# A change to a kernel

A Trainium2 kernel in raw Bass. Each change is traced through the code before it is run; then its result is given, and at the end why.

## The inputs

From the reference program:

~~~python
D_MODEL = 1024
BATCH = 1
SEQ = 1024
DEPTH = 2
N_EVEN = (DEPTH + 1) // 2
N_ODD = DEPTH // 2
N_DIR = 2
EPS = 1e-6
CONV_W = 4
SSD_WIDTH = D_MODEL
SSD_HEADDIM = 64
SSD_HEADS = SSD_WIDTH // SSD_HEADDIM
SSD_GROUPS = 4
SSD_HPG = SSD_HEADS // SSD_GROUPS
SSD_STATE = 128
SSD_XBC = SSD_WIDTH + 2 * SSD_GROUPS * SSD_STATE
SSD_CHUNK = 64
LRU_WIDTH = D_MODEL
LRU_BLOCKS = 16
LRU_BLOCK = LRU_WIDTH // LRU_BLOCKS
LRU_C = 8.0
CONV_CH = SSD_XBC + LRU_WIDTH
EVEN_IN = CONV_CH + SSD_WIDTH + LRU_WIDTH + N_DIR * SSD_HEADS
EVEN_MIX = SSD_WIDTH + LRU_WIDTH
HGRN_WIDTH = D_MODEL
HGRN_HEADDIM = 128
HGRN_HEADS = HGRN_WIDTH // HGRN_HEADDIM
HGRN_CHUNK = 32
HGRN_SCALE = HGRN_HEADDIM ** -0.5
ODD_IN = 5 * HGRN_WIDTH
D_FF = 4 * D_MODEL
kernel_name = 'hybrid_ssd_rglru_hgrn2_encoder'
~~~

The reference program's inputs, by name, type and shape:

~~~text
x: float32 [1, 1024, 1024]
even_w_in: float32 [1, 1024, 5152]
even_conv_w: float32 [1, 4, 3072]
even_conv_b: float32 [1, 3072]
ssd_a_log: float32 [1, 2, 16]
ssd_dt_bias: float32 [1, 2, 16]
ssd_d: float32 [1, 16]
ssd_norm_w: float32 [1, 1024]
lru_w_a: float32 [1, 2, 16, 64, 64]
lru_b_a: float32 [1, 2, 1024]
lru_w_x: float32 [1, 2, 16, 64, 64]
lru_b_x: float32 [1, 2, 1024]
lru_lambda: float32 [1, 2, 1024]
even_w_out: float32 [1, 2048, 1024]
odd_w_in: float32 [1, 1024, 5120]
hgrn_lb_logits: float32 [2, 1024]
hgrn_norm_w: float32 [1, 1024]
odd_w_out: float32 [1, 1024, 1024]
norm_mix: float32 [2, 1024]
norm_mlp: float32 [2, 1024]
mlp_w1: float32 [2, 1024, 4096]
mlp_w2: float32 [2, 4096, 1024]
norm_final: float32 [1024]
~~~

## The kernel

This version passes the check below. Parts that the changes do not touch are left out, as marked.

~~~python
import numpy as np
from contextlib import ExitStack, contextmanager
import concourse.bass as bass
from concourse import mybir
F32 = mybir.dt.float32
U32 = mybir.dt.uint32
F32R = mybir.dt.float32r
ACT = mybir.ActivationFunctionType
ALU = mybir.AluOpType
P = 128
S = 1024
D = 1024
KT = D // P
HALF = 512
NH = S // HALF
EPS = 1e-6
FF = 4 * D
@contextmanager
def phase(nc, tag):
    sems = []
    with ExitStack() as ctx:
        def sb(name, shape, dt=F32):
            return ctx.enter_context(nc.sbuf_tensor(f"{tag}_{name}", shape, dt))
        def sem(name):
            sems.append(nc.alloc_semaphore(f"{tag}_{name}"))
            return sems[-1]
        yield ctx, sb, sem
    nc.clear_and_free_semaphores(sems)
    nc.all_engine_barrier(sem_only=True)
class Gemm:
    def __init__(self, c, sb, sem, psum):
        self.raw = [sb(f"w_raw{s}", [P, KT * P], F32) for s in range(2)]
        self.hi = [sb(f"w_hi{s}", [P, KT, P], F32R) for s in range(2)]
        self.lo = [sb(f"w_lo{s}", [P, KT, P], F32R) for s in range(2)]
        self.psum = psum
        self.zero = c["zero"]
        self.raw_full = [sem(f"w_raw_full{s}") for s in range(2)]
        self.hi_done = sem("w_hi_done")
        self.w_ready = [sem(f"w_ready{s}") for s in range(2)]
        self.tile_done = [sem(f"tile_done{s}") for s in range(2)]
        self.psum_free = [sem(f"psum_free{s}") for s in range(2)]
    def load(self, sp, w, first, pairs, single=False):
        for s in range(2):
            sp.dma_start(self.raw[s][:], w[first + s]).then_inc(self.raw_full[s], 16)
        if pairs > 1:
            with sp.Fori(1, pairs) as i:
                for s in range(2):
                    sp.wait_ge(self.w_ready[s], i)
                    sp.dma_start(self.raw[s][:], w[2 * i + (first + s)]).then_inc(self.raw_full[s], 16)
        if single:
            sp.wait_ge(self.w_ready[0], pairs)
            sp.dma_start(self.raw[0][:], w[first + 2 * pairs]).then_inc(self.raw_full[0], 16)
    def split_slot(self, pool, i, s):
        hi = self.hi[s][:].rearrange("p k n -> p (k n)")
        lo = self.lo[s][:].rearrange("p k n -> p (k n)")
# ... lines 56 to 59 left out
    def split(self, pool, pairs, single=False):
        for s in range(2):
            self.split_slot(pool, 0, s)
        if pairs > 1:
            with pool.Fori(1, pairs) as i:
                for s in range(2):
                    pool.wait_ge(self.tile_done[s], i)
                    self.split_slot(pool, i, s)
        if single:
            pool.wait_ge(self.tile_done[0], pairs)
            self.split_slot(pool, pairs, 0)
    def tile(self, pe, i, s, act_hi, act_lo, before_k=None):
        pe.wait_ge(self.w_ready[s], i + 1)
        pe.wait_ge(self.psum_free[s], i + 1)
        for k in range(KT):
            if before_k is not None:
                before_k(k)
            for part, (w, a) in enumerate(((self.hi, act_hi), (self.hi, act_lo), (self.lo, act_hi))):
                for h in range(NH):
# ... lines 79 to 139 stand in the diff
    return ap.rearrange("p (h n) -> p h n", h=NH)
def setup_phase(nc, io, c):
    with phase(nc, "su") as (ctx, sb, sem):
        lam = sb("lam", [P, 2, KT])
        loaded, a_done, v_done = sem("loaded"), sem("act"), sem("dve")
        logit = sb("logit", [P, 2, KT])
        alog = sb("alog", [P, 32])
# ... lines 147 to 153 stand in the diff
        @block.sync
        def _(sp):
            for dst, src in loads:
                sp.dma_start(dst, src).then_inc(loaded, 16)
            sp.wait_ge(loaded, one)
# ... lines 159 to 162 left out
        def _(act):
            act.wait_ge(loaded, one)
            chain.act(act, a_done)
            act.activation(c["a_exp"][:], alog[:], ACT.Exp).then_inc(a_done, 1)
            act.wait_ge(v_done, 1)
            act.activation(c["lb_e"][:], c["lb_d"][:], ACT.Tanh, scale=0.5).then_inc(a_done, 1)
# ... lines 169 to 185 left out
class Softplus:
    def __init__(self, z, tmp, out, sign):
        self.z, self.tmp, self.out, self.sign = z, tmp, out, sign
# ... lines 189 to 223 left out
        block = ctx.enter_context(nc.Block())
# ... lines 225 to 243 left out
        def _(pool):
            g.split(pool, NP_)
# ... lines 246 to 326 left out
        up, acc, sc = ([sb(f"{n}{s}", [P, S + 4 if n == "up" else S]) for s in range(2)] for n in ("up", "acc", "sc"))
# ... lines 328 to 330 left out
        block = ctx.enter_context(nc.Block())
# ... lines 332 to 367 left out
        def _(pool):
            g.split(pool, XZ + BC, single=True)
# ... lines 370 to 446 left out
HH = HEADS // 2
CW = HH * HD
def ssd_coef_phase(nc, c, dt_t, co, psum):
    with phase(nc, "cf") as (ctx, sb, sem):
        W = CH * 2 * HEADS
        z, tmp, da = sb("z", [P, W]), [sb(f"tmp{j}", [P, W]) for j in range(3)], co["da"]
        tr, a_done, v_done, sums, exps = sem("tr"), sem("act"), sem("dve"), sem("sums"), sem("exps")
        flat = lambda t: t[:].rearrange("p c h -> p (c h)")
        sp_ = Softplus(z[:], tmp, flat(co["dt"]), 1.0)
        block = ctx.enter_context(nc.Block())
# ... lines 457 to 471 left out
        def _(act):
            act.wait_ge(tr, 1)
            act.activation(z[:], psum[0][:, 0, 0:W], ACT.Copy).then_inc(a_done, 1)
            act.wait_ge(a_done, 1)
            sp_.act(act, a_done, 1)
            act.wait_ge(sums, 1)
            for out, src in (("w", psum[1][:, 0, 0:W]), ("e", psum[1][:, 1, 0:W]), ("tot", psum[2][:, 0, 0:W])):
                act.activation(flat(co[out]), src, ACT.Exp).then_inc(exps, 1)
        @block.vector
        def _(dve):
            n = sp_.dve(dve, a_done, v_done, 3, 0)
            dve.scalar_tensor_tensor(out=da[:], in0=co["dt"][:], scalar=-1.0,
                                     in1=c["a_exp"][:].unsqueeze(1).to_broadcast([P, CH, 2 * HEADS]),
                                     op0=ALU.mult, op1=ALU.mult).then_inc(v_done, 1000 - n)
            dve.wait_ge(exps, 3)
            dve.tensor_tensor(co["cw"][:], co["dt"][:], co["w"][:], ALU.mult)
# ... lines 488 to 490 left out
        full = [sem(f"full{q}") for q in range(2)]
        xw_done, s_done, decayed, h_done = sem("xw_done"), sem("s_done"), sem("decayed"), sem("h_done")
        LAST = CH - 1
        block = ctx.enter_context(nc.Block())
# ... lines 495 to 498 left out
        def _(sp):
            def load(cc, q):
                sp.dma_start(bt[q][:], io["bt_d"][cc]).then_inc(full[q], 16)
                sp.dma_start(xs[q][:], io["xs_d"][cc]).then_inc(full[q], 16)
            load(LAST, 0)
            load(LAST - 1, 1)
            for j in range(2, LAST):
                sp.wait_ge(s_done, j - 1)
                load(LAST - j, j % 2)
        @block.gpsimd
        def _(pool):
            def step(j, q, i):
                pool.wait_ge(full[q], i * 32 + 32)
                pool.tensor_tensor(xw[q][:].rearrange("p (h d) -> p h d", h=HEADS),
                                   xs[q][:].rearrange("p (h d) -> p h d", h=HEADS),
                                   co["cw"][:, LAST - j, HEADS:].unsqueeze(2)
                                   .to_broadcast([P, HEADS, HD]), ALU.mult).then_inc(xw_done, 1)
            steps(pool, step)
        @block.tensor
        def _(pe):
            def step(j, q, i):
                pe.wait_ge(xw_done, j + 1)
                pe.wait_ge(h_done, j + 1)
                for gg in range(G):
                    mm = pe.matmul(psum[q][:, gg // 2, (gg % 2) * 256:(gg % 2) * 256 + 256],
                                   bt[q][:, gg * N_ST:(gg + 1) * N_ST], xw[q][:, gg * 256:(gg + 1) * 256],
                                   start=True, stop=True)
                mm.then_inc(s_done, 1)
            steps(pe, step)
# ... lines 528 to 548 left out
        xf, xb, xw, dx, y, y2 = (two(n, [P, CW]) for n in ("xf", "xb", "xw", "dx", "y", "y2"))
# ... lines 550 to 552 left out
        full = [sem(f"full{q}") for q in range(4)]
# ... lines 554 to 558 left out
        block = ctx.enter_context(nc.Block())
# ... lines 560 to 583 left out
            def load(i, m):
                h, c_ = m % 2, 2 * i + m // 2
                t = bass.ds(c_ * P, P)
                for dst, src in ((bc[m][:], io["b_d"][2 * h:2 * h + 2, :, t].rearrange("g p t -> p g t")),
                                 (cc_[m][:], io["c_d"][2 * h:2 * h + 2, :, t].rearrange("g p t -> p g t")),
                                 (xs[m][:], io["xs_d"][c_][:, h * CW:(h + 1) * CW]),
                                 (bt[m][:], io["bt_d"][c_][:, h * 256:(h + 1) * 256]),
                                 (z[m][:], io["z_d"][4 * h:4 * h + 4, :, t].rearrange("k p t -> p k t"))):
                    sp.dma_start(dst, src).then_inc(full[m], 16)
# ... lines 593 to 604 left out
                pool.tensor_tensor(rb[h][:], c["m_li"][:].unsqueeze(1).to_broadcast([P, HH, P]),
                                   coef("da", 1, i, m).to_broadcast([P, HH, P]), ALU.mult).then_inc(rb_ok[h], 1)
# ... lines 607 to 610 left out
                pool.tensor_tensor(heads(dx[h][:]), heads(xs[m][:]), c["d_skip"][:, h * HH:(h + 1) * HH].unsqueeze(2)
                                   .to_broadcast([P, HH, HD]), ALU.mult).then_inc(dx_ok[h], 1)
# ... lines 613 to 669 left out
        def _(act):
            for s in range(2):
                act.sem_inc(exp_ok[s], 1)
            def front(i, m):
                h, c_ = m % 2, 2 * i + m // 2
                act.wait_ge(seg[h], c_ + 1)
                act.wait_ge(back[h], c_ + 1)
                act.activation(ex[h][:].rearrange("p (g h) t -> p g (h t)", g=2), psum[0][:], ACT.Exp)\
                   .then_inc(exp_ok[h], 1)
            pipeline(act, front, none, none)
# ... lines 680 to 689 left out
                dve.tensor_tensor(rf[h][:], c["m_ui"][:].unsqueeze(1).to_broadcast([P, HH, P]),
                                  coef("da", 0, i, m).to_broadcast([P, HH, P]), ALU.mult).then_inc(rf_ok[h], 1)
# ... lines 692 to 716 left out
                dve.tensor_tensor(heads(hf[:, h, :]), heads(hf[:, h, :]), coef("tot", 0, i, m)
                                  .to_broadcast([P, HH, HD]), ALU.mult).then_inc(dstep, 1)
# ... lines 719 to 748 left out
GH = 8
GC = 64
NCH = S // GC
# ... lines 752 to 754 left out
def rsqrt_steps(dve, done, n, v, r, t, src, inv_n):
    def step(ins):
        nonlocal n
        n = n + 1
        ins.then_inc(done, 1)
        dve.wait_ge(done, n)
    step(dve.tensor_scalar(v, src, inv_n, EPS, ALU.mult, ALU.add))
    step(dve.tensor_scalar(t.bitcast(I32), v.bitcast(I32), 1, None, ALU.arith_shift_right))
    step(dve.tensor_scalar(r.bitcast(I32), t.bitcast(I32), -1.0, MAGIC, ALU.mult, ALU.add))
    for _ in range(4):
        step(dve.tensor_tensor(t, r, r, ALU.mult))
        step(dve.scalar_tensor_tensor(out=t, in0=t, scalar=-0.5, in1=v, op0=ALU.mult, op1=ALU.mult))
# ... lines 767 to 773 stand in the diff
        diag = sb("diag", [P, CH, P])
# ... lines 775 to 781 stand in the diff
                act.wait_ge(h_done, k + 1)
                act.activation(hi[:, k, :], h[k % 2][:], ACT.Copy).then_inc(hi_done, 1)
# ... lines 784 to 793 stand in the diff
                pe.wait_ge(diag_done, g + 1)
                if g >= 2:
                    pe.wait_ge(h_done, (g - 1) * per)
                for hh in range(NH):
                    mm = pe.matmul(psum[2 + g % 2][:, hh, :], c["ones"][:],
                                   diag[:, 4 * hh:4 * hh + 4, :], start=True, stop=True)
                mm.then_inc(spread, 1)
            for g in range(groups):
                if g >= 2:
                    pe.wait_ge(newton, (g - 2) * RSQRT_STEPS + 1)
                for k in range(g * per, (g + 1) * per):
                    pe.wait_ge(sq_done, k + 1)
                    for n in range(CH):
                        mm = pe.matmul(psum[g % 2][:, 0, n:n + 1], sq[k % 2][:, n * P:(n + 1) * P], c["ones"][:, 0:1],
                                       start=(k == g * per and n == 0), stop=(k == (g + 1) * per - 1),
                                       skip_group_check=True)
# ... lines 810 to 814 left out
        def _(dve):
            def split_lo(k):
                dve.wait_ge(hi_done, k + 1)
                dve.tensor_tensor(lo[:, k, :], h[k % 2][:], hi[:, k, :].bitcast(F32), ALU.subtract).then_inc(lo_done, 1)
            for g in range(groups):
                dve.wait_ge(sq_used, (g + 1) * per)
                rsqrt_steps(dve, newton, g * RSQRT_STEPS, v[:], r[:], t[:], psum[g % 2][:, 0, 0:CH], 1.0 / (per * P))
                if g >= 1:
                    dve.wait_ge(spread, g)
                dve.tensor_tensor(diag[:], c["ident"][:].unsqueeze(1).to_broadcast([P, CH, P]),
# ... lines 825 to 900 stand in the diff
        q, v = sb("q", [P, S]), sb("v", [P, S])
        kt, vt = two("kt", [P, CH, P]), sb("vt", [P, CH, P])
        at = two("at", [P, CH, P])
        m = two("m", [P, P, NCH])
        wb = sb("wrep", [P, P, NCH])
        tot, ws, w = two("tot", [P, 2 * NCH]), two("ws", [P, NCH - 1]), two("w", [P, NCH])
        tick = sb("tick", [P, 2])
        y, sqd, gate, o = sb("y", [P, S]), sb("sqd", [P, CH, P]), [sb(f"gate{b}", [P, S]) for b in range(2)], sb("o", [P, S])
        rv, rr, rt = (sb(n, [P, CH]) for n in ("rv", "rr", "rt"))
        (zeroed, th, lg, kdone, fsum, totd, xdone, wsum, wexp, en, kh_ok, ep, qh_ok, qcopy, vcopy, att, at_ok, kv, kv_ok,
         wbc, m_ok, ymm, ycopy, sqok, tr, trcopy, stat, newton, dg, bc, norm, o_ok, o_stored, gth) = (
# ... lines 912 to 914 left out
        block = ctx.enter_context(nc.Block())
# ... lines 916 to 931 left out
        KV_OPS = 4
        @block.sync
        def _(sp):
# ... lines 935 to 940 stand in the diff
            def turn(n, i, b, cur, prev, prev2):
                if cur:
                    for p_ in ((1, 2, 3) if b == 0 else (4, 5)):
# ... lines 944 to 946 left out
                if prev2:
                    sp.wait_ge(o_ok, n - 1)
                    sp.dma_start(io["hg_d"][n - 2], o[:]).then_inc(o_stored, 16)
# ... lines 950 to 960 left out
        def _(pool):
            g.split(pool, 5 * TURNS)
        @block.tensor
        def _(pe):
            def turn(n, i, b, cur, prev, prev2):
                def gemm(j):
                    if cur:
                        s, pair = slot(i, b, j)
                        g.tile(pe, pair, s, hi, lo)
                def kv_half(d, hf_, ps, wait_n):
                    for par, cs in kv_sets(d, hf_):
                        rows = slice(64 * par, 64 * par + 64)
                        for cc in cs:
                            jj = (cc // 2) % 4
                            mm = pe.matmul(ps[:, par, jj * P:(jj + 1) * P], kt[d][rows, cc // 2, :], vt[rows, cc // 2, :],
                                           start=True, stop=True)
                    mm.then_inc(kv, 1)
                def transposes(src, ps):
                    for n_ in range(CH):
                        mm = pe.transpose(ps[:, n_ // 4, (n_ % 4) * P:(n_ % 4 + 1) * P], src[:, n_ * P:(n_ + 1) * P],
# ... lines 981 to 1053 left out
        def _(act):
# ... lines 1055 to 1057 left out
            def turn(n, i, b, cur, prev, prev2):
# ... lines 1059 to 1115 left out
                if cur:
# ... lines 1117 to 1120 left out
                    s, pair = slot(i, b, 4)
# ... lines 1122 to 1124 left out
                    act.activation(half(gate[b][:]), psum[s][:], ACT.Tanh, scale=0.5).then_inc(gth, 1)
                    for dst, k_, ps in ((kt[1], 2, X), (vt, 3, Y)):
                        act.wait_ge(tr, 3 * n + k_)
                        act.activation(dst[:].rearrange("p (h c) t -> p h (c t)", h=NH), ps[:], ACT.Copy)\
# ... lines 1129 to 1131 left out
        def _(dve):
            dve.sem_inc(o_stored, 16)
            for d in range(2):
                dve.memset(at[d][:], 0.0).then_inc(zeroed, 1)
# ... lines 1136 to 1141 stand in the diff
                    rsqrt_steps(dve, newton, (n - 2) * RSQRT_STEPS, rv[:], rr[:], rt[:], X[:, 0, 0:CH], 1.0 / P)
# ... lines 1143 to 1154 stand in the diff
                    dve.scalar_tensor_tensor(out=half(y[:]), in0=half(y[:]), scalar=c["hg_gain"][:, bass.ds(n - 2, 1)],
                                             in1=X[:], op0=ALU.mult, op1=ALU.mult).then_inc(norm, 1)
                    dve.wait_ge(norm, n - 1)
                    dve.wait_ge(o_stored, (n - 1) * 16)
                    dve.tensor_tensor(o[:], y[:], gate[b][:], ALU.mult).then_inc(o_ok, 1)
                def kv_read(d, hf_, ps, k_):
                    dve.wait_ge(kv, (n - 1) * 4 + k_)
                    for par, cs in kv_sets(d, hf_):
# ... lines 1163 to 1165 left out
                        dve.tensor_tensor(m[d][:, :, sl].rearrange("p v c -> p c v"),
                                          ps[:, par, j0 * P:(j0 + st) * P].rearrange("p (c v) -> p c v", v=P),
                                          w[d][:, sl].unsqueeze(2).to_broadcast([P, st, P]), ALU.mult).then_inc(kv_ok, 1)
                if prev:
# ... lines 1170 to 1172 left out
                    kv_read(0, 1, Y, 1)
                    kv_read(0, 0, X, 2)
                if cur:
                    hd = bass.ds(n, 1)
                    for d in range(2):
                        dve.wait_ge(lg, 2 * n + d + 1)
# ... lines 1179 to 1185 stand in the diff
                        if prev:
                            dve.wait_ge(wsum, n * 2)
                        dve.tensor_copy(tot[d][:], gs[d][:, 31 if d == 0 else 0::32]).then_inc(totd, 1)
                    for d in range(2):
                        dve.wait_ge(totd, 2 * n + d + 1)
                        a_ = d
                        xv = blocks(gs[d][:])[:, :, a_, :]
                        dve.tensor_tensor(xv, xv, tot[d][:, a_::2].unsqueeze(2).to_broadcast([P, NCH, 32]), ALU.subtract)\
# ... lines 1194 to 1196 left out
                        dve.tensor_tensor(ws[d][:], tot[d][:, 1:2 * NCH - 2:2], tot[d][:, 2::2], ALU.add).then_inc(wsum, 1)
                if prev:
# ... lines 1199 to 1206 left out
                    dve.tensor_tensor_scan(fl(m[1][:])[:, ::-1], fl(wb[:])[:, ::-1], fl(m[1][:])[:, ::-1], 0.0,
                                           ALU.mult, ALU.add).then_inc(m_ok, 1)
                if cur:
# ... lines 1210 to 1213 left out
                    s, pair = slot(i, b, 2)
                    dve.wait_ge(g.psum_free[s], pair + 2)
                    for d in range(2):
                        dve.wait_ge(ep, 2 * n + d + 1)
                        dve.tensor_tensor(qh[d][:], qh[d][:], q[:], ALU.mult).then_inc(qh_ok, 1)
                    s, pair = slot(i, b, 4)
                    dve.wait_ge(gth, n + 1)
# ... lines 1221 to 1226 stand in the diff
W_ODD_OUT = W_ODD_IN + 5 * GH
# ... lines 1228 to 1293 stand in the diff
def cols(v):
    v = v.reshape(*v.shape[:-1], v.shape[-1] // P, P)
    return np.moveaxis(v, -1, 0)
# ... lines 1297 to 1299 left out
def layout(x, even_w_in, even_conv_w, even_conv_b, ssd_a_log, ssd_dt_bias, ssd_d,
# ... lines 1301 to 1305 left out
    x_, b_, c_, u_, z_, g_ = e[0:8], e[8:12], e[12:16], e[16:24], e[24:32], e[32:40]
    pair = lambda a, b: np.stack([a, b], 1).reshape(-1, P, 1024)
# ... lines 1308 to 1313 left out
    cw = even_conv_w[0].reshape(4, 24, P); cb = even_conv_b[0].reshape(24, P)
# ... lines 1315 to 1317 left out
        for hb in range(2):
# ... lines 1319 to 1324 left out
    A = lambda a: np.ascontiguousarray(a)
    return dict(
        xT=A(x[0].T.reshape(8, P, 1024).transpose(1, 0, 2)), w=A(w), gate_w=A(gw.reshape(8, P, 4 * P)),
# ... lines 1328 to 1330 left out
        ssd_norm=A(cols(ssd_norm_w[0])), hgrn_norm=A(cols(hgrn_norm_w[0])), lam=A(cols(lru_lambda[0])),
        lb_logits=A(cols(hgrn_lb_logits)),
        ones=np.ones((P, P), f), ident=np.eye(P, dtype=f),
        m_ui=(s <= t).astype(f), m_us=(s < t).astype(f), m_li=(s >= t).astype(f), m_ls=(s > t).astype(f),
        m_f=A((same & (s <= t)).astype(np.uint32)), m_b=A((same & (s >= t)).astype(np.uint32)),
        scan0=A(np.tile((np.arange(1024) % 32 != 0).astype(f), (P, 1))),
    )
def kernel(**inputs):
# ... lines 1339 to 1342 left out
    io = {name: nc.dram_tensor(f"in_{name}", a.shape, mybir.dt.from_np(a.dtype), kind="ExternalInput").ap()
          for name, a in arrays.items()}
    io["out"] = nc.dram_tensor("out_y", [P, KT, S], F32, kind="ExternalOutput").ap()
# ... lines 1346 to 1348 left out
~~~

## The check

Each version is built for the chip and then run in the instruction-level simulator with its race detector on. The run must end, and the outputs must be finite and agree with the reference within bounds. A version can fail by a data race, a semaphore race, a deadlock, NaN or inf, wrong values, a read of memory that it has not written, or a refusal by the build. The simulator fills memory that was never written with NaN and refuses most reads of bytes that still belong to an earlier tile.

## Change 1, to the kernel above

~~~diff
--- before.py
+++ after.py
@@ -79,61 +79,6 @@
                     mm = pe.matmul(self.psum[s][:, h, :], w[s][:, k, :], a[:, k, h * HALF:(h + 1) * HALF],
                                    start=(k == 0 and part == 0), stop=(k == KT - 1 and part == 2))
         mm.then_inc(self.tile_done[s], 1)
-def mlp_phase(nc, c, x, w, first, hi, lo, psum, tag):
-    with phase(nc, tag) as (ctx, sb, sem):
-        g = Gemm(c, sb, sem, psum)
-        hid_hi, hid_lo = sb("hid_hi", [P, KT, S], F32R), sb("hid_lo", [P, KT, S], F32R)
-        relu, sq = [sb(f"relu{s}", [P, S]) for s in range(2)], sb("sq", [P, S])
-        relu_done, sq_done, hi_done, hid_ready, x_done = (sem(n) for n in ("relu", "sq", "hhi", "hid", "x"))
-        BL = FF // (KT * P)
-        PR = KT // 2
-        block = ctx.enter_context(nc.Block())
-        @block.sync
-        def _(sp):
-            g.load(sp, w, first, BL * 2 * PR)
-        @block.gpsimd
-        def _(pool):
-            g.split(pool, BL * 2 * PR)
-        @block.tensor
-        def _(pe):
-            with pe.Fori(0, BL) as b:
-                with pe.Fori(0, PR) as i:
-                    for s in range(2):
-                        g.tile(pe, b * (2 * PR) + i, s, hi, lo)
-                with pe.Fori(0, PR) as i:
-                    for s in range(2):
-                        g.tile(pe, b * (2 * PR) + i + PR, s, hid_hi, hid_lo,
-                               (lambda k: pe.wait_ge(hid_ready, b * KT + (k + 2))) if s == 0 else None)
-        @block.scalar
-        def _(act):
-            for s in range(2):
-                act.sem_inc(g.psum_free[s], 1)
-            act.sem_inc(sq_done, 2)
-            with act.Fori(0, BL) as b:
-                with act.Fori(0, PR) as i:
-                    for s in range(2):
-                        act.wait_ge(g.tile_done[s], b * (2 * PR) + i + 1)
-                        act.wait_ge(sq_done, b * KT + (2 * i + (s + 1)))
-                        act.activation(relu[s][:].rearrange("p (h n) -> p h n", h=NH), psum[s][:], ACT.Relu).then_inc(g.psum_free[s], 1)
-                        act.wait_ge(g.psum_free[s], b * (2 * PR) + i + 2)
-                        act.wait_ge(hid_ready, b * KT + (2 * i + (s + 1)))
-                        act.activation(sq[:], relu[s][:], ACT.Square).then_inc(sq_done, 1)
-        @block.vector
-        def _(dve):
-            dve.sem_inc(hid_ready, 1)
-            with dve.Fori(0, BL) as b:
-                with dve.Fori(0, PR) as i:
-                    for s in range(2):
-                        dve.wait_ge(sq_done, b * KT + (2 * i + (s + 3)))
-                        dve.tensor_copy(hid_hi[:, 2 * i + s, :], sq[:]).then_inc(hi_done, 1)
-                        dve.wait_ge(hi_done, b * KT + (2 * i + (s + 1)))
-                        dve.tensor_tensor(hid_lo[:, 2 * i + s, :], sq[:], hid_hi[:, 2 * i + s, :].bitcast(F32),
-                                          ALU.subtract).then_inc(hid_ready, 1)
-                with dve.Fori(0, PR) as i:
-                    for s in range(2):
-                        dve.wait_ge(g.tile_done[s], b * (2 * PR) + i + (PR + 1))
-                        dve.tensor_tensor(x[:, 2 * i + s, :].rearrange("p (h n) -> p h n", h=NH), psum[s][:],
-                                          x[:, 2 * i + s, :].rearrange("p (h n) -> p h n", h=NH), ALU.add).then_inc(g.psum_free[s], 1)
 G, N_ST, HEADS, HD = 4, 128, 16, 64
 CH = S // P
 def half(ap):
@@ -147,7 +92,7 @@
         tmp = [sb(f"tmp{j}", [P, 2 * KT]) for j in range(3)]
         block = ctx.enter_context(nc.Block())
         loads = [(c[n][:], io[n]) for n in ("gains", "conv_w", "conv_b", "dt_bias", "ssd_norm", "hgrn_norm", "ones",
-                                            "ident", "m_ui", "m_us", "m_li", "m_ls", "m_f", "m_b", "scan0", "gate_b")]
+                                            "ident", "m_ui", "m_us", "m_li", "m_ls", "gate_b")]
         loads += [(c["d_skip"][:], io["d_skip"].to_broadcast([P, HEADS])), (alog[:], io["a_log"].to_broadcast([P, 32])),
                   (lam[:], io["lam"]), (logit[:], io["lb_logits"])]
         one = 16 * len(loads)
@@ -767,7 +712,7 @@
         step(dve.scalar_tensor_tensor(out=r, in0=t, scalar=1.5, in1=r, op0=ALU.add, op1=ALU.mult))
     return n
 RSQRT_STEPS = 15
-def norm_phase(nc, c, src, groups, gain, hi, lo, psum, tag, out=None, store=None):
+def norm_phase(nc, c, src, groups, gain, hi, lo, psum, tag, load=None):
     per = KT // groups
     with phase(nc, tag) as (ctx, sb, sem):
         sq, h = [sb(f"sq{b}", [P, S]) for b in range(2)], [sb(f"h{b}", [P, S]) for b in range(2)]
@@ -775,7 +720,13 @@
         v, r, t = (sb(n, [P, CH]) for n in ("v", "r", "t"))
         sq_done, sq_used, newton, diag_done, spread, h_done, hi_done, lo_done = (
             sem(n) for n in ("sq_done", "sq_used", "newton", "diag_done", "spread", "h_done", "hi_done", "lo_done"))
+        full = [sem(f"full{q}") for q in range(4)]
         block = ctx.enter_context(nc.Block())
+        if load is not None:
+            @block.sync
+            def _(sp):
+                for k in range(KT):
+                    sp.dma_start(src[:, k, :], load[:, k, :]).then_inc(full[k % 4], 16)
         @block.scalar
         def _(act):
             def split_hi(k):
@@ -784,10 +735,11 @@
             for k in range(KT):
                 if k >= 2:
                     act.wait_ge(sq_used, k - 1)
+                if load is not None:
+                    act.wait_ge(full[k % 4], 16 * (k // 4 + 1))
                 act.activation(sq[k % 2][:], src[:, k, :], ACT.Square).then_inc(sq_done, 1)
-            if out is None:
-                for k in range(KT):
-                    split_hi(k)
+            for k in range(KT):
+                split_hi(k)
         @block.tensor
         def _(pe):
             def spread_group(g):
@@ -825,76 +777,20 @@
                                   r[:].unsqueeze(2).to_broadcast([P, CH, P]), ALU.mult).then_inc(diag_done, 1)
                 dve.wait_ge(spread, g + 1)
                 for k in range(g * per, (g + 1) * per):
-                    if out is None and k >= 2:
+                    if k >= 2:
                         dve.wait_ge(lo_done, k - 1)
-                    dst = h[k % 2][:] if out is None else out[:, k, :]
-                    dve.scalar_tensor_tensor(out=half(dst), in0=half(src[:, k, :]), scalar=gain[:, k:k + 1],
+                    dve.scalar_tensor_tensor(out=half(h[k % 2][:]), in0=half(src[:, k, :]), scalar=gain[:, k:k + 1],
                                              in1=psum[2 + g % 2][:], op0=ALU.mult, op1=ALU.mult).then_inc(h_done, 1)
-                    if out is None and k >= 1:
+                    if k >= 1:
                         split_lo(k - 1)
-            if out is None:
-                split_lo(KT - 1)
-        if store is not None:
-            @block.sync
-            def _(sp):
-                stored = sem("stored")
-                for k in range(KT):
-                    sp.wait_ge(h_done, k + 1)
-                    sp.dma_start(store[:, k, :], out[:, k, :]).then_inc(stored, 16)
-                sp.wait_ge(stored, 16 * KT)
-def split_phase(nc, src, hi, lo, tag):
-    with phase(nc, tag) as (ctx, sb, sem):
-        y = [sb(f"y{k}", [P, S]) for k in range(2)]
-        full, hi_done, lo_done = [sem(f"full{b}") for b in range(2)], sem("hi_done"), sem("lo_done")
-        block = ctx.enter_context(nc.Block())
-        @block.sync
-        def _(sp):
-            for k in range(KT):
-                if k >= 2:
-                    sp.wait_ge(lo_done, k - 1)
-                sp.dma_start(y[k % 2][:], src[k]).then_inc(full[k % 2], 16)
-        @block.scalar
-        def _(act):
-            for k in range(KT):
-                act.wait_ge(full[k % 2], 16 * (k // 2 + 1))
-                act.activation(hi[:, k, :], y[k % 2][:], ACT.Copy).then_inc(hi_done, 1)
-        @block.vector
-        def _(dve):
-            for k in range(KT):
-                dve.wait_ge(hi_done, k + 1)
-                dve.tensor_tensor(lo[:, k, :], y[k % 2][:], hi[:, k, :].bitcast(F32), ALU.subtract).then_inc(lo_done, 1)
-def out_phase(nc, io, c, x, first, halves, psum, tag):
-    with phase(nc, tag) as (ctx, sb, sem):
-        g = Gemm(c, sb, sem, psum[0:2])
-        PR = KT // 2
-        block = ctx.enter_context(nc.Block())
-        @block.sync
-        def _(sp):
-            g.load(sp, io["w"], first, PR * len(halves))
-        @block.gpsimd
-        def _(pool):
-            g.split(pool, PR * len(halves))
-        @block.tensor
-        def _(pe):
-            for b, (hi, lo) in enumerate(halves):
-                with pe.Fori(0, PR) as i:
-                    for s in range(2):
-                        g.tile(pe, i + b * PR, s, hi, lo)
-        @block.vector
-        def _(dve):
-            for s in range(2):
-                dve.sem_inc(g.psum_free[s], 1)
-            for b in range(len(halves)):
-                with dve.Fori(0, PR) as i:
-                    for s in range(2):
-                        dve.wait_ge(g.tile_done[s], i + (b * PR + 1))
-                        dve.tensor_tensor(half2(x, 2 * i + s), psum[s][:], half2(x, 2 * i + s), ALU.add)\
-                           .then_inc(g.psum_free[s], 1)
+            split_lo(KT - 1)
 def half2(x, k):
     return x[:, bass.ds(k, 1), :].rearrange("p k (h n) -> p (k h) n", h=NH)
 def gla_phase(nc, io, c, first, hi, lo, psum):
     with phase(nc, "gl") as (ctx, sb, sem):
         g = Gemm(c, sb, sem, psum[0:2])
+        scan0, masks = sb("scan0", [P, S]), [sb(n, [P, P], U32) for n in ("m_f", "m_b")]
+        const_full = sem("const_full")
         X, Y = psum[2], psum[3]
         two = lambda n, shape: [sb(f"{n}{d}", shape) for d in ("f", "b")]
         kk, gs, qh, kh = (two(n, [P, S]) for n in ("k", "gs", "qh", "kh"))
@@ -935,6 +831,8 @@
             wt = io["w"]
             for s in range(2):
                 sp.dma_start(g.raw[s][:], wt[first + s]).then_inc(g.raw_full[s], 16)
+            for dst, n in ((scan0, "scan0"), (masks[0], "m_f"), (masks[1], "m_b")):
+                sp.dma_start(dst[:], io[n]).then_inc(const_full, 16)
             def weights(pair, s):
                 sp.wait_ge(g.w_ready[s], pair)
                 sp.dma_start(g.raw[s][:], wt[2 * pair + (first + s)]).then_inc(g.raw_full[s], 16)
@@ -1136,6 +1034,7 @@
                 dve.memset(w[d][:, d * (NCH - 1):d * (NCH - 1) + 1], 0.0).then_inc(zeroed, 1)
                 dve.memset(m[d][:, :, d * (NCH - 1):d * (NCH - 1) + 1], 0.0).then_inc(zeroed, 1)
             dve.wait_ge(zeroed, 6)
+            dve.wait_ge(const_full, 48)
             def turn(n, i, b, cur, prev, prev2):
                 if prev2:
                     dve.wait_ge(stat, n - 1)
@@ -1143,12 +1042,12 @@
                     dve.tensor_tensor(sqd[:], c["ident"][:].unsqueeze(1).to_broadcast([P, CH, P]),
                                       rr[:].unsqueeze(2).to_broadcast([P, CH, P]), ALU.mult).then_inc(dg, 1)
                 if prev:
-                    for d, (ps, mask) in enumerate(((X, "m_f"), (Y, "m_b"))):
+                    for d, (ps, mask) in enumerate(((X, masks[0]), (Y, masks[1]))):
                         dve.wait_ge(att, n * 2 - 1 + d)
                         if prev2:
                             dve.wait_ge(ymm, n - 1)
                         dve.memset(tick[:, d:d + 1], 0.0)
-                        dve.copy_predicated(at[d][:], c[mask][:].unsqueeze(1).to_broadcast([P, CH, P]),
+                        dve.copy_predicated(at[d][:], mask[:].unsqueeze(1).to_broadcast([P, CH, P]),
                                             ps[:].rearrange("p h (c t) -> p (h c) t", t=P)).then_inc(at_ok, 1)
                 if prev2:
                     dve.wait_ge(bc, n - 1)
@@ -1179,7 +1078,7 @@
                         dve.tensor_scalar(kk[d][:], kk[d][:], c["noml"][:, hd], c["oml"][:, hd], ALU.mult, ALU.add)\
                            .then_inc(kdone, 1)
                         t_ = slice(None) if d == 0 else slice(None, None, -1)
-                        dve.tensor_tensor_scan(gs[d][:, t_], c["scan0"][:], gs[d][:, t_], 0.0, ALU.mult, ALU.add)\
+                        dve.tensor_tensor_scan(gs[d][:, t_], scan0[:], gs[d][:, t_], 0.0, ALU.mult, ALU.add)\
                            .then_inc(fsum, 1)
                     for d in range(2):
                         dve.wait_ge(fsum, 2 * n + d + 1)
@@ -1221,6 +1120,212 @@
                     dve.scalar_tensor_tensor(out=half(gate[b][:]), in0=half(gate[b][:]), scalar=1.0, in1=psum[s][:],
                                              op0=ALU.add, op1=ALU.mult).then_inc(g.psum_free[s], 1)
             turns(dve, turn)
+class RmsParts:
+    def __init__(self, c, sb, sem, diag, sums, spread):
+        self.c, self.diag, self.sums, self.spread = c, diag, sums, spread
+        self.v, self.r, self.t = (sb(n, [P, CH]) for n in ("rms_v", "rms_r", "rms_t"))
+        self.summed, self.newton, self.diag_done, self.spread_done = (
+            sem(n) for n in ("summed", "newton", "diag_done", "spread_done"))
+    def pe_sums(self, pe, acc):
+        for n in range(CH):
+            mm = pe.matmul(self.sums[:, 0, n:n + 1], acc[:, n * P:(n + 1) * P], self.c["ones"][:, 0:1],
+                           start=(n == 0), stop=True, skip_group_check=True)
+        mm.then_inc(self.summed, 1)
+    def dve_roots(self, dve):
+        dve.wait_ge(self.summed, 1)
+        rsqrt_steps(dve, self.newton, 0, self.v[:], self.r[:], self.t[:], self.sums[:, 0, 0:CH], 1.0 / D)
+        dve.tensor_tensor(self.diag[:].rearrange("p (c t) -> p c t", c=CH),
+                          self.c["ident"][:].unsqueeze(1).to_broadcast([P, CH, P]),
+                          self.r[:].unsqueeze(2).to_broadcast([P, CH, P]), ALU.mult).then_inc(self.diag_done, 1)
+    def pe_spread(self, pe):
+        pe.wait_ge(self.diag_done, 1)
+        for hh in range(NH):
+            mm = pe.matmul(self.spread[:, hh, :], self.c["ones"][:], self.diag[:, hh * HALF:(hh + 1) * HALF],
+                           start=True, stop=True)
+        mm.then_inc(self.spread_done, 1)
+def scale_phase(nc, c, x, acc, gain, psum, tag, hi=None, lo=None, store=None):
+    with phase(nc, tag) as (ctx, sb, sem):
+        diag, h = sb("diag", [P, S]), [sb(f"h{b}", [P, S]) for b in range(2)]
+        rms = RmsParts(c, sb, sem, diag, psum[0], psum[1])
+        h_done, hi_done, lo_done, stored = sem("h_done"), sem("hi_done"), sem("lo_done"), sem("stored")
+        block = ctx.enter_context(nc.Block())
+        parts = hi is not None
+        @block.sync
+        def _(sp):
+            for k in range(KT):
+                if not parts:
+                    sp.wait_ge(h_done, k + 1)
+                sp.dma_start(store[:, k, :], x[:, k, :]).then_inc(stored, 16)
+            sp.wait_ge(stored, 16 * KT)
+        @block.tensor
+        def _(pe):
+            rms.pe_sums(pe, acc)
+            rms.pe_spread(pe)
+        @block.scalar
+        def _(act):
+            if parts:
+                for k in range(KT):
+                    act.wait_ge(h_done, k + 1)
+                    act.activation(hi[:, k, :], h[k % 2][:], ACT.Copy).then_inc(hi_done, 1)
+        @block.vector
+        def _(dve):
+            def split_lo(k):
+                dve.wait_ge(hi_done, k + 1)
+                dve.tensor_tensor(lo[:, k, :], h[k % 2][:], hi[:, k, :].bitcast(F32), ALU.subtract).then_inc(lo_done, 1)
+            rms.dve_roots(dve)
+            dve.wait_ge(rms.spread_done, 1)
+            for k in range(KT):
+                if parts and k >= 2:
+                    dve.wait_ge(lo_done, k - 1)
+                dst = h[k % 2][:] if parts else x[:, k, :]
+                dve.scalar_tensor_tensor(out=half(dst), in0=half(x[:, k, :]), scalar=gain[:, k:k + 1],
+                                         in1=psum[1][:], op0=ALU.mult, op1=ALU.mult).then_inc(h_done, 1)
+                if parts and k >= 1:
+                    split_lo(k - 1)
+            if parts:
+                split_lo(KT - 1)
+def tail_phase(nc, io, c, x, acc, x_src, y_src, last, other, halves, first, gain, psum, tag):
+    with phase(nc, tag) as (ctx, sb, sem):
+        g = Gemm(c, sb, sem, psum[0:2])
+        t = [sb(f"t{s}", [P, S]) for s in range(2)]
+        sq, rstd = sb("sq", [P, S]), sb("rstd", [P, S])
+        rms = RmsParts(c, sb, sem, sq, psum[2], psum[3])
+        y_full = [sem(f"y_full{s}") for s in range(2)]
+        (x_full, y_hi, y_ready, x_hi, x_ready, sq_done, acc_done, rstd_done, squared, hid_hi, hid_ready) = (
+            sem(n) for n in ("x_full", "y_hi", "y_ready", "x_hi", "x_ready", "sq_done", "acc_done", "rstd_done",
+                             "squared", "hid_hi", "hid_ready"))
+        BL = FF // D
+        PR = KT // 2
+        BASE = halves * PR
+        PAIRS = BASE + BL * 2 * PR
+        ya = other if halves == 2 else last
+        (y_hi_t, y_lo_t), (n_hi, n_lo), (h_hi, h_lo) = ya, other, last
+        block = ctx.enter_context(nc.Block())
+        def stage_pairs(eng, body, start=0):
+            with eng.Fori(start, PR) as i:
+                for s in range(2):
+                    body(i, s)
+        @block.sync
+        def _(sp):
+            for s in range(2):
+                sp.dma_start(g.raw[s][:], io["w"][first + s]).then_inc(g.raw_full[s], 16)
+            for k in range(KT):
+                if k >= 2:
+                    sp.wait_ge(y_ready, k - 1)
+                sp.dma_start(t[k % 2][:], y_src[k]).then_inc(y_full[k % 2], 16)
+            with sp.Fori(1, PAIRS) as i:
+                for s in range(2):
+                    sp.wait_ge(g.w_ready[s], i)
+                    sp.dma_start(g.raw[s][:], io["w"][2 * i + (first + s)]).then_inc(g.raw_full[s], 16)
+        @block.gpsimd
+        def _(pool):
+            g.split(pool, PAIRS)
+        @block.tensor
+        def _(pe):
+            g.tile(pe, 0, 0, y_hi_t, y_lo_t, lambda k: pe.wait_ge(y_ready, k + 1))
+            g.tile(pe, 0, 1, y_hi_t, y_lo_t)
+            stage_pairs(pe, lambda i, s: g.tile(pe, i, s, y_hi_t, y_lo_t), 1)
+            if halves == 2:
+                stage_pairs(pe, lambda i, s: g.tile(pe, i + PR, s, h_hi, h_lo))
+            def spread(k):
+                if k == PR:
+                    rms.pe_spread(pe)
+            def stage2(b, i, s):
+                wait = (lambda k: pe.wait_ge(hid_ready, b * KT + (k + 1))) if s == 0 else None
+                g.tile(pe, b * (2 * PR) + (i + (BASE + PR)), s, h_hi, h_lo, wait)
+            g.tile(pe, BASE, 0, n_hi, n_lo, lambda k: pe.wait_ge(x_ready, k + 1))
+            pe.wait_ge(acc_done, KT + 1)
+            rms.pe_sums(pe, acc)
+            g.tile(pe, BASE, 1, n_hi, n_lo, spread)
+            stage_pairs(pe, lambda i, s: g.tile(pe, i + BASE, s, n_hi, n_lo), 1)
+            stage_pairs(pe, lambda i, s: stage2(0, i, s))
+            with pe.Fori(1, BL) as b:
+                stage_pairs(pe, lambda i, s: g.tile(pe, b * (2 * PR) + (i + BASE), s, n_hi, n_lo))
+                stage_pairs(pe, lambda i, s: stage2(b, i, s))
+        @block.scalar
+        def _(act):
+            for k in range(KT):
+                act.dma_start(x[:, k, :], x_src[:, k, :]).then_inc(x_full, 16)
+            for k in range(KT):
+                act.wait_ge(y_full[k % 2], 16 * (k // 2 + 1))
+                act.activation(y_hi_t[:, k, :], t[k % 2][:], ACT.Copy).then_inc(y_hi, 1)
+            def square(i, s, done):
+                act.wait_ge(acc_done, 2 * i + (s + done))
+                act.activation(sq[:], at(x, 2 * i + s), ACT.Square).then_inc(sq_done, 1)
+            def last_half(i, s):
+                act.wait_ge(g.psum_free[s], i + (BASE - PR + 2))
+                act.activation(at(n_hi, 2 * i + s), at(x, 2 * i + s), ACT.Copy, scale=gain[:, bass.ds(2 * i + s, 1)])\
+                   .then_inc(x_hi, 1)
+                square(i, s, 1)
+            def hidden(b, i, s):
+                n = b * KT + (2 * i + (s + 1))
+                act.wait_ge(g.psum_free[s], b * (2 * PR) + (i + (BASE + 2)))
+                act.activation(t[s][:], t[s][:], ACT.Square).then_inc(squared, 1)
+                act.wait_ge(squared, n)
+                act.activation(at(h_hi, 2 * i + s), t[s][:], ACT.Copy).then_inc(hid_hi, 1)
+            stage_pairs(act, last_half)
+            act.wait_ge(rms.spread_done, 1)
+            act.activation(half(rstd[:]), psum[3][:], ACT.Copy).then_inc(rstd_done, 1)
+            with act.Fori(0, BL) as b:
+                stage_pairs(act, lambda i, s: hidden(b, i, s))
+            def last_sums(i, s):
+                act.wait_ge(g.psum_free[s], i + (PAIRS - PR + 2))
+                square(i, s, KT + 2)
+            stage_pairs(act, last_sums)
+        @block.vector
+        def _(dve):
+            for s in range(2):
+                dve.sem_inc(g.psum_free[s], 1)
+            dve.memset(acc[:], 0.0).then_inc(acc_done, 1)
+            for k in range(KT):
+                dve.wait_ge(y_hi, k + 1)
+                dve.tensor_tensor(y_lo_t[:, k, :], t[k % 2][:], y_hi_t[:, k, :].bitcast(F32), ALU.subtract)\
+                   .then_inc(y_ready, 1)
+            dve.wait_ge(y_ready, KT)
+            dve.wait_ge(x_full, 16 * KT)
+            def add(pair, i, s):
+                dve.wait_ge(g.tile_done[s], pair + 1)
+                dve.tensor_tensor(half2(x, 2 * i + s), psum[s][:], half2(x, 2 * i + s), ALU.add)\
+                   .then_inc(g.psum_free[s], 1)
+            def add_square(i, s, squares, sums):
+                dve.wait_ge(sq_done, 2 * i + (s + 1 + squares))
+                dve.wait_ge(acc_done, 2 * i + (s + sums))
+                dve.tensor_tensor(acc[:], acc[:], sq[:], ALU.add).then_inc(acc_done, 1)
+            def last_half(i, s):
+                add(i + (BASE - PR), i, s)
+                dve.wait_ge(x_hi, 2 * i + (s + 1))
+                dve.scalar_tensor_tensor(out=at(n_lo, 2 * i + s), in0=at(x, 2 * i + s),
+                                         scalar=gain[:, bass.ds(2 * i + s, 1)], in1=at(n_hi, 2 * i + s).bitcast(F32),
+                                         op0=ALU.mult, op1=ALU.subtract).then_inc(x_ready, 1)
+                add_square(i, s, 0, 1)
+            def hidden(b, i, s):
+                n = b * KT + (2 * i + (s + 1))
+                dve.wait_ge(g.tile_done[s], b * (2 * PR) + (i + (BASE + 1)))
+                dve.scalar_tensor_tensor(out=half(t[s][:]), in0=psum[s][:], scalar=0.0, in1=half(rstd[:]),
+                                         op0=ALU.max, op1=ALU.mult).then_inc(g.psum_free[s], 1)
+                dve.wait_ge(hid_hi, n)
+                dve.tensor_tensor(at(h_lo, 2 * i + s), t[s][:], at(h_hi, 2 * i + s).bitcast(F32), ALU.subtract)\
+                   .then_inc(hid_ready, 1)
+                dve.wait_ge(hid_ready, n)
+            if halves == 2:
+                stage_pairs(dve, lambda i, s: add(i, i, s))
+            stage_pairs(dve, last_half)
+            dve.wait_ge(acc_done, KT + 1)
+            rms.dve_roots(dve)
+            dve.memset(acc[:], 0.0).then_inc(acc_done, 1)
+            dve.wait_ge(rstd_done, 1)
+            def stage2(b, i, s):
+                add(b * (2 * PR) + (i + (BASE + PR)), i, s)
+            with dve.Fori(0, BL - 1) as b:
+                stage_pairs(dve, lambda i, s: hidden(b, i, s))
+                stage_pairs(dve, lambda i, s: stage2(b, i, s))
+            stage_pairs(dve, lambda i, s: hidden(BL - 1, i, s))
+            def last_sums(i, s):
+                stage2(BL - 1, i, s)
+                add_square(i, s, KT, KT + 2)
+            stage_pairs(dve, last_sums)
+def at(t, k):
+    return t[:, bass.ds(k, 1), :].rearrange("p k n -> p (k n)")
 W_EVEN_OUT = 2 * (PAIRS_LRU + PAIRS_XZ + PAIRS_BC) + 1
 W_MLP0 = W_EVEN_OUT + 2 * KT
 W_ODD_IN = W_MLP0 + 2 * FF // P
@@ -1228,66 +1333,51 @@
 W_MLP1 = W_ODD_OUT + KT
 CONST = dict(
     gains=[P, 5, KT], conv_w=[P, 24, 4], conv_b=[P, 24], gate_b=[P, KT, 4], dt_bias=[2 * HEADS, 1], ssd_norm=[P, KT],
-    hgrn_norm=[P, KT], d_skip=[P, HEADS], ones=[P, P], ident=[P, P], m_ui=[P, P], m_us=[P, P], m_li=[P, P], m_ls=[P, P],
-    m_f=[P, P], m_b=[P, P], scan0=[P, S],
+    hgrn_norm=[P, KT], d_skip=[P, HEADS], ones=[P, P], ident=[P, P],
     a_exp=[P, 2 * HEADS], lb_e=[P, KT], lb_d=[P, KT], lru_rate=[P, 2, KT], lru_rate2=[P, 2, KT], lru_rate_n=[P, 2, KT],
     gate_bh=[P, KT, 4], oml=[P, KT], noml=[P, KT], lnb=[P, KT], hg_gain=[P, KT], zero=[P, 1])
+TRIANGLES = ("m_ui", "m_us", "m_li", "m_ls")
 SCRATCH = dict(yb_d=[KT, P, S], hg_d=[KT, P, S], z_d=[KT, P, S], xs_d=[CH, P, D], b_d=[G, P, S], c_d=[G, P, S],
                bt_d=[CH, P, G * N_ST], x_d=[P, KT, S])
 def encoder(nc, io):
     with ExitStack() as ctx:
-        sb = lambda n, shape, dt=F32: ctx.enter_context(nc.sbuf_tensor(n, shape, dt))
-        c = {n: sb(f"c_{n}", shape, U32 if n in ("m_f", "m_b") else F32) for n, shape in CONST.items()}
         psum = [ctx.enter_context(nc.psum_tensor(f"ps{b}", [P, NH, HALF], F32)) for b in range(4)]
-        parts = lambda n: (ctx.enter_context(nc.sbuf_tensor(f"{n}_{part}", [P, KT, S], F32R)) for part in ("hi", "lo"))
         io = dict(io, **{n: nc.dram_tensor(n, shape, F32).ap() for n, shape in SCRATCH.items()})
+        keep = lambda stack, n, shape, dt=F32, **side: stack.enter_context(nc.sbuf_tensor(n, shape, dt, **side))
+        pair = lambda stack, n: tuple(keep(stack, f"{n}_{part}", [P, KT, S], F32R) for part in ("hi", "lo"))
+        c = {n: keep(ctx, f"c_{n}", shape) for n, shape in CONST.items()}
         gain = lambda n: c["gains"][:, n, :]
-        setup_phase(nc, io, c)
-        u_guard = nc.sbuf_tensor("u", [P, KT, S], F32, side="right")
-        with ExitStack() as ssd:
-            sb0 = lambda n, shape, dt=F32: ssd.enter_context(nc.sbuf_tensor(n, shape, dt))
-            dt_t = sb0("dt_t", [2 * HEADS, S])
-            co = {n: sb0(f"co_{n}", [P, CH, 2 * HEADS]) for n in ("dt", "da", "w", "e", "tot", "cw")}
-            with nc.sbuf_tensor("h0_hi", [P, KT, S], F32R) as hi, nc.sbuf_tensor("h0_lo", [P, KT, S], F32R) as lo:
-                with nc.sbuf_tensor("x_first", [P, KT, S], F32) as x:
-                    copy_phase(nc, x, io["xT"], "xa")
-                    norm_phase(nc, c, x, 1, gain(0), hi, lo, psum, "na")
-                lru_phase(nc, io, c, hi, lo, psum)
-                conv_phase(nc, io, c, hi, lo, psum, dt_t)
-            ssd_coef_phase(nc, c, dt_t, co, psum)
-            with nc.sbuf_tensor("hb", [P, CH, D], F32) as hb:
-                u = u_guard.__enter__()
-                ssd_back_states_phase(nc, io, co, hb, psum)
-                ssd_phase(nc, io, c, co, hb, u, psum)
-        hi, lo = parts("h")
-        norm_phase(nc, c, u, G, c["ssd_norm"], hi, lo, psum, "nu")
-        u_guard.__exit__(None, None, None)
-        with nc.sbuf_tensor("x_even", [P, KT, S], F32) as x:
-            copy_phase(nc, x, io["xT"], "xb")
-            with nc.sbuf_tensor("yb_hi", [P, KT, S], F32R) as yb_hi, nc.sbuf_tensor("yb_lo", [P, KT, S], F32R) as yb_lo:
-                split_phase(nc, io["yb_d"], yb_hi, yb_lo, "sb")
-                out_phase(nc, io, c, x, W_EVEN_OUT, [(yb_hi, yb_lo), (hi, lo)], psum, "oe")
-            norm_phase(nc, c, x, 1, gain(1), hi, lo, psum, "nb")
-            mlp_phase(nc, c, x, io["w"], W_MLP0, hi, lo, psum, "me")
-            norm_phase(nc, c, x, 1, gain(2), hi, lo, psum, "nc")
-            copy_phase(nc, io["x_d"], x, "xc")
-        gla_phase(nc, io, c, W_ODD_IN, hi, lo, psum)
-        with nc.sbuf_tensor("x_odd", [P, KT, S], F32) as x:
-            copy_phase(nc, x, io["x_d"], "xd")
-            split_phase(nc, io["hg_d"], hi, lo, "sh")
-            out_phase(nc, io, c, x, W_ODD_OUT, [(hi, lo)], psum, "oo")
-            norm_phase(nc, c, x, 1, gain(3), hi, lo, psum, "nd")
-            mlp_phase(nc, c, x, io["w"], W_MLP1, hi, lo, psum, "mo")
-            norm_phase(nc, c, x, 1, gain(4), hi, lo, psum, "ne", out=x, store=io["out"])
-def copy_phase(nc, dst, src, tag):
-    with phase(nc, tag) as (ctx, sb, sem):
-        copied = sem("copied")
-        block = ctx.enter_context(nc.Block())
-        @block.sync
-        def _(sp):
-            for k in range(KT):
-                sp.dma_start(dst[:, k, :], src[:, k, :]).then_inc(copied, 16)
-            sp.wait_ge(copied, 16 * KT)
+        with ExitStack() as at_right:
+            with ExitStack() as ssd:
+                c.update({n: keep(ssd, f"c_{n}", [P, P]) for n in TRIANGLES})
+                dt_t = keep(ssd, "dt_t", [2 * HEADS, S])
+                co = {n: keep(ssd, f"co_{n}", [P, CH, 2 * HEADS]) for n in ("dt", "da", "w", "e", "tot", "cw")}
+                setup_phase(nc, io, c)
+                with ExitStack() as proj:
+                    h = pair(proj, "h0")
+                    with nc.sbuf_tensor("x0", [P, KT, S], F32) as x:
+                        norm_phase(nc, c, x, 1, gain(0), *h, psum, "na", load=io["xT"])
+                    lru_phase(nc, io, c, *h, psum)
+                    conv_phase(nc, io, c, *h, psum, dt_t)
+                ssd_coef_phase(nc, c, dt_t, co, psum)
+                with nc.sbuf_tensor("hb", [P, CH, D], F32) as hb:
+                    u = keep(at_right, "u", [P, KT, S], side="right")
+                    ssd_back_states_phase(nc, io, co, hb, psum)
+                    ssd_phase(nc, io, c, co, hb, u, psum)
+            h = pair(ctx, "h")
+            even = ExitStack()
+            y = pair(even, "y0")
+            norm_phase(nc, c, u, G, c["ssd_norm"], *y, psum, "nu")
+        with even:
+            x, acc = keep(even, "x1", [P, KT, S]), keep(even, "acc1", [P, S])
+            tail_phase(nc, io, c, x, acc, io["xT"], io["yb_d"], y, h, 2, W_EVEN_OUT, gain(1), psum, "te")
+            scale_phase(nc, c, x, acc, gain(2), psum, "nc", *h, store=io["x_d"])
+        gla_phase(nc, io, c, W_ODD_IN, *h, psum)
+        with ExitStack() as odd:
+            y = pair(odd, "y1")
+            x, acc = keep(odd, "x2", [P, KT, S]), keep(odd, "acc2", [P, S])
+            tail_phase(nc, io, c, x, acc, io["x_d"], io["hg_d"], y, h, 1, W_ODD_OUT, gain(3), psum, "to")
+            scale_phase(nc, c, x, acc, gain(4), psum, "ne", store=io["out"])
 def tiles(w):
     K, N = w.shape
     return w.reshape(K // 1024, 8, P, N // P, P).transpose(0, 3, 2, 1, 4).reshape(K // 1024, N // P, P, 1024)
~~~

### Trace

1. Hunks in order.
 - `mlp_phase` removed.
 - `setup_phase` no longer loads `m_f`, `m_b`, `scan0`.
 - `norm_phase` loses `out`/`store` and gains `load`, with `full[0..3]` and eight DMAs on SP.
 - `split_phase` and `out_phase` removed.
 - `gla_phase` owns `scan0` and `masks`, loaded on `const_full`.
 - `RmsParts`, `scale_phase`, `tail_phase` and `at` added, using psum[0..3], `acc`, `sq`, `rstd`, `t`.
 - `CONST` trimmed, `TRIANGLES` added, `encoder` restacked, `copy_phase` removed.

2. GLA constants. Three DMAs add 16 each to `const_full`, and DVE waits for 48, the full total. The first uses of `masks` and `scan0` come in `turn`, after that wait. The names `m_f`, `m_b` and `scan0` are still keys of `layout`. This closes.

3. Setup. The triangles enter `c` through `c.update(...)` before `setup_phase`, so `c["m_ui"]` exists. The printed reads of them, such as `c["m_li"]`, are in the SSD phases inside the `ssd` stack. Closed.

4. `norm_phase` with `load=io["xT"]`. SP runs `for k in range(KT): sp.dma_start(src[:, k, :], load[:, k, :]).then_inc(full[k % 4], 16)` with no wait in the loop.
 - `full[0]` receives DMA 0 and DMA 4; `full[1]` 1 and 5; `full[2]` 2 and 6; `full[3]` 3 and 7.
 - ACT waits `act.wait_ge(full[k % 4], 16 * (k // 4 + 1))`: for k=0 full[0]>=16, for k=3 full[3]>=16, for k=4 full[0]>=32, for k=7 full[3]>=32.
 - Question: can the wait for k=0 be met by something other than DMA 0? SP issues DMA 4 without waiting for DMA 0 or for ACT, so both can be in flight with up to 32 increments heading for one semaphore. The Trainium skill's DMA page says that each transfer's engines post their +1 independently, that completion is not FIFO per issuing engine, and that two DMAs in flight on one semaphore can let the first threshold pass before the first transfer has landed.
 - With k=16 engines, 15 increments of DMA 0 and one of DMA 4 make 16 while one share of DMA 0 is missing. ACT would then read `src[:, 0, :]` partly unwritten.
 - The waits for 32 are full totals and are sound. The waits for 16 at k=0..3 are not.
 - Could an ordering elsewhere save it? The only gates in this phase are `sq_used` and `h_done`, on ACT, DVE and PE; none is waited on by SP. It stays open.

5. Do the other partial waits share that shape? In `ssd_back_states_phase`, slot q takes two DMAs, the wait is 32 per round, and the next load to that slot waits on `s_done`. In the new tail, `y_full[k % 2]` gets its next DMA only after `sp.wait_ge(y_ready, k - 1)`; for k=2 that is y_ready>=1, which follows ACT's wait for 16. `x_full` is waited only at 128 and `stored` only at 128. So the fault of step 4 is confined to `norm_phase`.

6. Tail, first half. With `halves == 2`, `last = y` and `other = h`, so `yb_d` is split into h, while y keeps the normed u. PAIRS = 8 + 4*8 = 40, or 80 tiles: 16 for the output and 64 for the MLP, which matches `W_MLP0 = W_EVEN_OUT + 2 * KT`. For halves 1, BASE=4 gives 8 tiles and `W_MLP1 = W_ODD_OUT + KT`. PE's tile 0 waits `y_ready` k+1, up to 8.

7. Does the write of `n_hi` into h overwrite tiles still being read as y? ACT waits psum_free[s] >= i+BASE-PR+2 = i+6. DVE makes it so after tile_done[s] >= i+5, which is the second half. Matmuls complete in program order, so the first half's reads are over. With halves 1, y and h are distinct. Closed.

8. `acc` and `sq`.
 - The memset gives acc_done=1. Add k waits sq_done>=k+1 and acc_done>=k+1. ACT's square k waits acc_done>=k+1, so `sq` is free. After eight adds the value is 9, and PE waits KT+1=9.
 - `dve_roots` waits `summed`, then writes its diagonal into `sq`, whose readers are done.
 - The second memset gives 10. The last sums wait k+10 on `acc_done`, and DVE waits sq_done>=k+9. Counts agree.

9. Can the spread inside tile BASE, s=1 deadlock? PE waits `diag_done` at k=4. DVE reaches `dve_roots` after acc_done 9 and needs only `summed`, raised by PE earlier. No cycle. `rstd` is copied after `spread_done`, and DVE waits `rstd_done` before `hidden`. psum[2] and psum[3] are separate from the Gemm's tiles.

10. Hidden blocks. For b=0, i=0, s=0, DVE waits tile_done[0]>=BASE+1, writes `t[0]` and raises psum_free[0] to BASE+2. ACT waits that value, squares in place, waits `squared` 1 and writes `h_hi`. DVE waits `hid_hi` 1 and writes `h_lo`. In a middle trip, b=2, i=1, s=1, n=16+4=20, and tile_done[1]>=16+1+BASE+1 implies block 1's stage 2 was finished before `h_hi` is overwritten. The last block, b=3, i=3, s=1, has n=32, and PE's last wait is b*8+8=32. The last adds raise psum_free to PAIRS+1, which is what ACT waits for at i=3 (3+PAIRS-4+2). Closed.

11. Space in the tail, per partition, in bytes.
 - Two pairs 131072, `x` 32768, `acc` 4096, Gemm 24576, `t` 8192, `sq` and `rstd` 8192: 208896. RMS scratch 96.
 - CONST: gains 160, conv_w 384, conv_b 96, gate_b 128, dt_bias 4, ssd_norm and hgrn_norm 64, d_skip 64, ones and ident 1024, a_exp 128, lb_e and lb_d 64, lru rates 192, gate_bh 128, oml, noml, lnb and hg_gain 128, zero 4: 2568.
 - Total 211560 against about 208 KiB, leaving about 1,200. `u` has left the right side when `at_right` closes, before `x1` is made. It fits, with modest room for padding.

12. `scale_phase`. The even call stores `x` unmodified while DVE only reads it. The final call writes `x` in place, and each store waits `h_done` k+1. `sp.wait_ge(stored, 128)` ends both, so `x_d` is in DRAM before the odd tail reads it. Operands are legal: each DVE instruction takes one PSUM tensor at most.

13. Weighing. The tail's counts, aliases and space close. What remains is step 4, in the first phase after setup: waits for 16 on `full[0..3]` while a second DMA on the same semaphore is already in flight. It does not depend on the values, because increments of either DMA can meet the wait. The unordered read of `src` is its consequence, and the wait itself is the fault met first. The forecast is a semaphore race on `full` in phase "na". The remaining doubt is whether the detector treats two DMAs of one queue as ordered.

Verdict before the run: it fails with a semaphore race (chance of passing: 16 in 100).

### Result

The version failed with a semaphore race.

~~~text
SemaphoreRace: Activation (I-166) waits for semaphore $108 na_full0 >= 16, which can be met by SP (I-155) (incremented it to 16) and also by SP (I-159) (incremented it to 32): on hardware the wait may pass after either.
~~~

## Trying a fix

Step 4 found it. The wait for 16 on `na_full0` is ACT's for k=0; SP's I-155 is DMA 0, raising it to 16, and I-159 is DMA 4, raising it to 32 while possibly still in flight beside DMA 0. Each of the eight loads needs its own semaphore.

~~~diff
--- before.py
+++ after.py
@@ -721,5 +721,5 @@
         sq_done, sq_used, newton, diag_done, spread, h_done, hi_done, lo_done = (
             sem(n) for n in ("sq_done", "sq_used", "newton", "diag_done", "spread", "h_done", "hi_done", "lo_done"))
-        full = [sem(f"full{q}") for q in range(4)]
+        full = [sem(f"full{q}") for q in range(KT)]
         block = ctx.enter_context(nc.Block())
         if load is not None:
@@ -727,5 +727,5 @@
             def _(sp):
                 for k in range(KT):
-                    sp.dma_start(src[:, k, :], load[:, k, :]).then_inc(full[k % 4], 16)
+                    sp.dma_start(src[:, k, :], load[:, k, :]).then_inc(full[k], 16)
         @block.scalar
         def _(act):
@@ -737,5 +737,5 @@
                     act.wait_ge(sq_used, k - 1)
                 if load is not None:
-                    act.wait_ge(full[k % 4], 16 * (k // 4 + 1))
+                    act.wait_ge(full[k], 16)
                 act.activation(sq[k % 2][:], src[:, k, :], ACT.Square).then_inc(sq_done, 1)
             for k in range(KT):
~~~

With `KT` semaphores, each receives one DMA, so 16 is its full total and no other load can meet the wait. ACT waits for all eight before the phase ends. The phase then holds sixteen semaphores, and SBUF use is unchanged. The first failure came early, so the new tail has not been proved by a run: its counts close on paper, but its narrow space margin and numerical bounds remain the main risk. Chance of passing: 83 in 100.

The patched version passed the check.

The run confirms that the race is gone and that the tail passes too; the patched version was not run on a chip. The patch cures the fault and keeps all eight loads ungated. "Each of the eight loads needs its own semaphore" is too strong: waits for each semaphore's full total, or a gate that holds each of DMAs 4 to 7 until the earlier DMA on its semaphore has landed, would also do. The forecast's space risk was already settled, since the failing version had been built.

## Why change 1 failed

The rule that decides the case is in the message and in the Trainium skill's DMA page: a transfer's engines finish independently, so with two transfers in flight on one semaphore a partial threshold does not prove that the first has landed. Before the change, `copy_phase` loaded `x` and ended with `sp.wait_ge(copied, 16 * KT)`, the full total, before `norm_phase` began. A chip could be harmed: `Square` could read stale bytes of `src[:, 0, :]`, as the page reports from trn2 in another program.

The trace in hindsight. The forecast was right, and step 4 decided it. One statement in that step is false: "The only gates in this phase are `sq_used` and `h_done`"; the phase also waits on `newton`, `sq_done`, `diag_done`, `spread`, `hi_done` and `lo_done`. None is waited on by SP, so the conclusion stands. Step 5's "confined to `norm_phase`" was not checked against the `full` waits of `ssd_phase`, which lie in left-out lines; the passing run reports no race there. The result settles step 13's doubt for this case: the increments of these two DMAs issued by SP, with no wait between them, are not taken as ordered. The tail counts of steps 6 to 10 and the space total of 211560 bytes recount correctly, and the patched version keeps those lines and sizes.

To carry over. When DMAs that share a semaphore can be in flight together, check that each wait counts every increment that can have been issued to that semaphore by then. A wait for less is sound only if each increment that it does not count is ordered after the wait, or after the increments that it counts; a semaphore per transfer, or a gate before the next transfer, gives that.
